# A change to a kernel

A Trainium2 kernel in raw Bass. Each change is traced through the code before it is run; then its result is given, and at the end why.

## The inputs

From the reference program:

~~~python
D_MODEL = 1024
BATCH = 1
SEQ = 256
DEPTH = 2
N_MEM = 256
D_MIX = D_MODEL
CONV_HEADS = 4
CONV_DIM = D_MIX // 4
CONV_WIDTH = 3
REC_HEADS = 4
REC_DIM = D_MIX // 2
REC_HEAD_DIM = REC_DIM // REC_HEADS
REC_EXPAND = 128
REC_FDIM = REC_HEADS * REC_EXPAND
CHUNK = 64
POOL_DIM = D_MIX - CONV_DIM - REC_DIM
POOL_WINDOWS = (2, 4, 8, 16)
POOL_GROUP = POOL_DIM // len(POOL_WINDOWS)
D_IN = 3 * CONV_DIM + 2 * REC_FDIM + 2 * REC_DIM + POOL_DIM
CA_HEADS = 4
CA_HEAD_DIM = D_MODEL // CA_HEADS
D_FF = 2816
ALPHA = (2.0 * DEPTH) ** 0.25
BETA = (8.0 * DEPTH) ** -0.25
LN_EPS = 1e-5
RMS_EPS = 1e-6
DEPTH_2 = 1
PLE_DIM = 256
LRU_WIDTH = D_MODEL
LRU_BLOCKS = 8
LRU_BLOCK = LRU_WIDTH // LRU_BLOCKS
CONV_WIDTH_2 = 4
LRU_C = 8.0
LRU_A_MIN = 0.9
LRU_A_MAX = 0.999
GLA_HEADS = 4
GLA_DK = D_MODEL // 2 // GLA_HEADS
GLA_DV = D_MODEL // GLA_HEADS
GLA_RANK = 16
GLA_TAU = 16.0
GLA_CHUNK = 64
N_EXPERTS = 32
TOP_K = 4
D_FF_2 = D_MODEL
SWIGLU_LIMIT = 7.0
SWIGLU_ALPHA = 1.702
def setup_inputs(seed=0):
    out = dict(first_inputs(seed))
    for name, value in second_inputs(seed + 1).items():
        if name != "x":
            out[name + "_2"] = value
    return out
def setup_inputs(seed=0):
    import zlib
    import numpy as np
    out = dict(_drawn_inputs(seed))
    spreads = {}
    factors = {'rec_norm_g': 4.74,
     'pool_scale': 3.691,
     'ln2_g_2': 8.66,
     'ln2_b_2': 8.146,
     'w_ple_gate_2': 23.656,
     'b_ple_gate_2': 200.0,
     'p_2': 5.97,
     'w_ple_2': 5.932}
    for name, (base, spread) in spreads.items():
        noise = np.random.default_rng([zlib.crc32(name.encode()), seed]).standard_normal(out[name].shape)
        drawn = base * np.exp(spread * noise) if base else spread * noise
        out[name] = __import__('jax').numpy.asarray(drawn.astype(out[name].dtype))
    for name, factor in factors.items():
        out[name] = (out[name] * factor).astype(out[name].dtype)
    return out
~~~

## The kernel

This version passes the check below. Parts that the changes do not touch are left out, as marked.

~~~python
from contextlib import ExitStack, contextmanager
import numpy as np
import concourse.bass as bass
from concourse import mybir
F32 = mybir.dt.float32
F32R = mybir.dt.float32r
U8 = mybir.dt.uint8
ALU = mybir.AluOpType
ACT = mybir.ActivationFunctionType
AX = mybir.AxisListType
P = 128
T = 256
TT = T // P
D = 1024
# ... lines 15 to 29 left out
CAP = 64
# ... lines 31 to 37 left out
Q, K, PR, SU, FQ, FK, AA, AX_, V, Y = 0, 1024, 2048, 3072, 4096, 5120, 6144, 7168, 7680, 9728
MEMT, KT, VM, CC, UP = 11776, 13824, 15872, 17920, 18432
PU, SA, SB, PM, TC = 8704, 18948, 19492, 20036, 20548
XC, XA, R, IG, TH = 11776, 13824, 13824, 15904, 17952
WORK = 20804
HDH, HDL, MEMH = Q, PR, MEMT
WH, XH, XL, ML = 6, 9, 10, 11
LNP = {0: KT, 1: PR, 2: KT, 3: IG, "A": IG, "B": IG}
BDOWN, BUPROWS, ROUTER, BEFORE = 5120, TH + 1024, 20000, 20256
# ... lines 47 to 66 left out
    def __init__(self, book, sem, key, unit=1):
        self.book, self.sem, self.key, self.unit = book, sem, key, unit
        self.n, self.loops = 0, []
    def add(self, name):
        self.n += 1
        assert (self.key, name) not in self.book.place, (self.key, name)
        self.book.place[self.key, name] = (self.n, tuple(self.loops))
        return self.sem
    def at(self, name, plus=0, **iters):
        if self.book.old_place is None:
            return 1
        n, loops = self.book.old_place[self.key, name]
        v = plus + n
        for loop in loops:
            per = self.book.old_per[self.key, loop]
            it = iters[loop] if loop in iters else self.book.iters[loop]
            if per and not (isinstance(it, int) and it == 0):
                v = v + it * per
        return v * self.unit
# ... lines 86 to 100 left out
class Fork:
# ... lines 102 to 104 left out
        self.most = list(self.start)
# ... lines 106 to 119 left out
    def level(self, branch, ln):
        mark = (self.name, "level")
        self.book.place[ln.key, mark + (branch,)] = (ln.n, ())
        if self.book.old_place is not None:
            most = max(self.book.old_place[ln.key, mark + (b,)][0] for b in ("few", "many"))
            if most > ln.n:
                self.eng.wait_ge(ln.sem, ln.n)
                self.eng.sem_inc(ln.sem, most - ln.n)
# ... lines 128 to 150 left out
def program(nc, book, a):
    book.iters = {}
    with ExitStack() as ctx:
# ... lines 154 to 157 left out
        with nc.sbuf_tensor("ring", [P, RING, SLOT], F32) as ring, nc.sbuf_tensor("work", [P, WORK], F32) as work:
# ... lines 159 to 162 left out
        work_halves, at = {}, 0
# ... lines 164 to 170 left out
        hn = sb("hn", [P, TT, D])
        hT = sb("hT", [P, DT, T])
        ident = sb("ident", [P, P])
        ones = sb("ones", [P, P])
# ... lines 175 to 183 left out
        small = sb("small", [P, 64])
        most = sb("most", [P, 1], mybir.dt.int32)
# ... lines 186 to 192 left out
        ps = ctx.enter_context(nc.psum_tensor("ps", [P, 8, 512], F32))
        loaded = [line(f"loaded{s}", 16) for s in range(SPARE + 2)]
        used = [line(f"used{s}") for s in range(SPARE + 2)]
        emptied = [line(f"emptied{b}") for b in range(8)]
        pe_full = line("pe_full")
        act_done = line("act_done")
        dve_done = line("dve_done")
# ... lines 200 to 202 left out
        sel_ready = line("sel_ready")
        h_ready = line("h_ready")
        x_in = [line(f"x_in{t}", 16) for t in range(TT)]
        lnp_in = line("lnp_in", 16)
# ... lines 207 to 217 left out
        def w(off, size, shape=None, **kw):
            v = work[:, off:off + size]
            return v.rearrange(shape, **kw) if shape else v
# ... lines 221 to 281 left out
        def before_ln(tag):
            n, L = tag if len(tag) == 2 else (tag[0], 0)
            return {0: ("x",) if L == 0 else (3, L - 1), 1: (0, L), 2: (1, L), 3: (2, L), "A": (3, LAYERS - 1),
                    "B": ("A",)}[n]
# ... lines 286 to 312 left out
        def _(sp):
            xin = a["x"].rearrange("a (t p) n -> p (a t) n", p=P)
            sp.dma_start(ident[:], a["c_ident"]).then_inc(x_in[0].add("ident"), 16)
            for t in range(TT):
                sp.dma_start(h[:, t, :], xin[:, t, :]).then_inc(x_in[t].add("x"), 16)
            pos, size = [0], [WH]
            def load(name, src, shape, part=P, **kw):
                s = pos[0] % size[0]
                pos[0] += 1
# ... lines 322 to 332 left out
            def load_pair(name, second, src):
                n = pos[0] % len(CELLS)
                pos[0] += 2
# ... lines 336 to 347 left out
                if s == RING:
                    sp.wait_ge(dve_done.sem, dve_done.at(("y", "g", 3)))
                elif s == RING + 2:
# ... lines 351 to 357 stand in the diff
                dst = w(lo - off, 2 * step, "p (s n) -> p s n", s=2)[:, :, off:off + SLOT]
                sp.dma_start(dst, src.rearrange("p (s n) -> p s n", s=2)).then_inc(loaded[s].sem, 16)
            def load_spare(name, second, src):
# ... lines 361 to 367 left out
            def rows(wt, k0, n=2):
                return wt.rearrange("(k p) n -> p k n", p=P)[:, k0:k0 + n, :]
            def ln_params(tag, g, b, i=0):
                at = LNP[tag[0]]
                sp.wait_ge(h_ready.sem, h_ready.at(("h", before_ln(tag))))
                for half, x in enumerate((g, b)):
                    sp.dma_start(w(at + half * D, D), x[i:i + 1, :].to_broadcast([P, D]))\
                        .then_inc(lnp_in.add((tag, half)), 16)
            def params():
# ... lines 377 to 384 left out
                for b, group in enumerate((COLS1, COLS2)):
# ... lines 386 to 496 left out
            sp.dma_start(w(BEFORE, 256), a["c_moe"].rearrange("p a n -> p (a n)")).then_inc(tables.add("before"), 16)
# ... lines 498 to 555 left out
        def _(pe):
# ... lines 557 to 560 left out
            def open_bank(b, name):
                emptied[b].add(name)
                pe.wait_ge(emptied[b].sem, emptied[b].at(name))
            def evacuated(b, name):
                pe.wait_ge(emptied[b].sem, emptied[b].at(name, 1))
# ... lines 566 to 571 left out
            def full(mm, name):
                mm.then_inc(pe_full.add(name), 1)
# ... lines 574 to 624 left out
            def transposes(tag, t, src):
                b = t_bank(tag, t)
                open_bank(b, ("T", tag, t))
                open_bank(b + 1, ("T", tag, t))
                for k in range(DT):
                    if tag != ("x",) and k == 0:
                        pe.wait_ge(dve_done.sem, dve_done.at(("hn half", tag, t)))
                    if tag != ("x",) and k == 4:
                        normed(tag, t)
                    mm = pe.transpose(ps[:, b + k // 4, (k % 4) * P:(k % 4) * P + P], src[:, t, strip(tag, k)],
                                      ident[:])
                full(mm, ("T", tag, t))
            def normed(tag, t):
                pe.wait_ge(dve_done.sem, dve_done.at(("hn", tag, t)))
# ... lines 639 to 700 left out
            def ffn(tag, before, after):
# ... lines 702 to 712 left out
                def hid(c):
                    def lhs(kk, t):
# ... lines 715 to 989 left out
            def w2o_part(j, kk, t, halves_of=(0, 1)):
                s, tok = slot_of[f"w2o{j}"], slice(t * P, t * P + P)
                if j:
                    high, low = out_high(j), ring_halves[s]
                    x_high, x_low = y_high(j)[:, kk, tok], y_low(j)[:, kk, tok]
                    terms = ((x_high, high), (x_low, high), (x_high, low))
                else:
                    terms = ((yT[:, kk, tok], ring[:, s, :]),)
                for half in halves_of:
                    o = kk * D + half * 512
                    for n, (x, wt) in enumerate(terms):
                        mm = pe.matmul(ps[:, acc_bank(after, t) + half, :], x, wt[:, o:o + 512],
# ... lines 1002 to 1010 left out
            after = ("A",)
            y_part(0)
            for t in range(TT):
                open_bank(acc_bank(after, t), "w2o")
                open_bank(acc_bank(after, t) + 1, "w2o")
# ... lines 1016 to 1018 left out
            def w2o_last(t):
                for half in range(2):
                    for kk in range(2):
                        mm = w2o_part(3, kk, t, (half,))
                    if half == 0:
                        full(mm, ("half", after, t))
# ... lines 1025 to 1030 left out
            full(w2o_last(0), ("t0", after))
# ... lines 1032 to 1035 left out
            transposes(after, 0, hn)
            release(w2o_last(1), "w2o3")
            def router(t):
                turned_copied(after, t)
                open_bank(2 * t, ("router", t))
                pe.matmul(ps[:, 2 * t, 0:32], ones[0:1, :], brout[0:1, :], start=True, stop=False)
# ... lines 1042 to 1044 left out
                full(mm, ("router", t))
            def embedding(t, half):
                b = acc_bank(after, t) + half
                open_bank(b, ("ple", t, half))
                for kk in range(2):
                    mm = pe.matmul(ps[:, b, :], w(PTURN + kk * T + t * P, P),
                                   w(V + kk * D + half * 512, 512), start=(kk == 0), stop=(kk == 1))
                full(mm, ("ple", t, half))
            pe.wait_ge(ple_in.sem, ple_in.at("wple"))
            turned_copied(after, 0)
            open_bank(1, "ptok")
            for t in range(TT):
                for kt in range(2):
                    mm = pe.transpose(ps[:, 1, kt * T + t * P:kt * T + t * P + P],
                                      w(PTOK + t * 256 + kt * P, P), ident[:])
# ... lines 1060 to 1092 stand in the diff
                        open_bank(4 + 2 * t + half, "bd")
                        mm = pe.matmul(ps[:, 4 + 2 * t + half, :], group(work, t, half)[:, GT:GT + P],
                                       group(work, t, half)[:, BDOWN:BDOWN + 512], start=True, stop=True)
                full(mm, "bd")
# ... lines 1097 to 1099 left out
            def whole_rows(name, lhs, is_first, is_last, here=False):
                s = slot_of[name] if here else arrived(name)
                for kk in range(2):
                    for t in range(TT):
                        for half in range(2):
                            mm = pe.matmul(ps[:, 4 + 2 * t + half, :], lhs(kk, t),
                                           cell(s)[:, kk * D + half * 512:kk * D + half * 512 + 512],
                                           start=(is_first and kk == 0), stop=(is_last and kk == 1))
                mm.then_inc(used[s].sem, 1)
            def gather_rows(name):
                open_bank(2, name)
                for t in range(TT):
                    for half in range(2):
                        mm = pe.matmul(ps[half * CAP:half * CAP + CAP, 2, :], work[:, GS + t * CAP:GS + t * CAP + CAP],
                                       h[:, t, half * 512:half * 512 + 512], start=(t == 0), stop=(t == TT - 1))
                full(mm, name)
            def combine(name):
                for t in range(TT):
                    for half in range(2):
                        lo = half * CAP
                        mm = pe.matmul(ps[:, 4 + 2 * t + half, :], work[lo:lo + CAP, GGT + t * P:GGT + t * P + P],
                                       work[lo:lo + CAP, YS:YS + 512], start=False, stop=False,
                                       skip_group_check=True)
                        if name == "end few":
                            full(mm, (name, t, half))
                if name != "end few":
# ... lines 1126 to 1132 stand in the diff
                            pe.matmul(ps[:, 4 + 2 * t + half, :], group(work, t, half)[:, GT:GT + P],
                                      group(spare, t, half)[:, 0, 0:512], start=False, stop=False,
                                      skip_group_check=True)
                def gate_up(ph):
                    for x in range(2):
                        open_bank(x, (ph, "gu", x))
                    def gate_up_half(k, x):
                        s = slot_of[weight(ph, "u", k)]
                        for lo, c0 in ((0, 0), (CAP, D)):
                            mm = pe.matmul(ps[lo:lo + CAP, x, :], work[:, XG + k * CAP:XG + k * CAP + CAP],
# ... lines 1143 to 1154 left out
                    for x in range(2):
                        for k in (DT - 2, DT - 1):
# ... lines 1157 to 1161 left out
                            elif k == DT - 1:
                                full(mm, (ph, "gu", 0))
                def combine_last():
                    pe.wait_ge(emptied[3].sem, emptied[3].at((TURN, "y"), 1, few=TURNS - 1))
                    pe.wait_ge(emptied[2].sem, emptied[2].at((TURN, "GT"), 1, few=TURNS - 1))
                    combine((LAST, "back"))
                def rows_turned(name, turned_name):
                    evacuated(2, name)
                    open_bank(0, turned_name)
                    for b in range(4):
                        mm = pe.transpose(ps[:, 0, b * P:b * P + P],
                                          rows_of[:, bass.ds(CH * (b // 2) + b % 2, P, step=2)], ident[:])
                    full(mm, turned_name)
                def turned(ph, x):
                    pe.wait_ge(emptied[x].sem, emptied[x].at((ph, "gu", x), 1))
                    emptied[x].add((ph, "gut", x))
                    for f in range(4):
                        mm = pe.transpose(ps[:, x, f * P:f * P + P],
                                          gut[:, bass.ds(512 * x + f, P, step=4)], ident[:])
                    full(mm, (ph, "gut", x))
                def gates_turned(ph):
                    open_bank(2, (ph, "GT"))
                    if ph == LAST:
                        pe.wait_ge(dve_done.sem, dve_done.at("last gates"))
                    for t in range(TT):
                        mm = pe.transpose(ps[:, 2, t * P:t * P + P], work[:, GG + t * P:GG + t * P + P], ident[:])
                    full(mm, (ph, "GT"))
                def down(ph):
                    open_bank(3, (ph, "y"))
                    for j in range(4):
# ... lines 1192 to 1195 left out
                        for kk in range(2):
                            f = 2 * j + kk
                            for half in range(2):
                                mm = pe.matmul(ps[half * CAP:half * CAP + CAP, 3, :],
                                               work[:, ACTS + f * CAP:ACTS + f * CAP + CAP],
                                               cell(s)[:, kk * D + half * 512:kk * D + half * 512 + 512],
                                               start=(f == 0), stop=(f == DT - 1))
                        mm.then_inc(used[s].sem, 1)
                def expert(ph):
# ... lines 1205 to 1207 left out
                    if ph != LAST:
                        pe.wait_ge(sel_ready.sem, sel_ready.at((ph, "sel")))
# ... lines 1210 to 1224 left out
                pe.wait_ge(dve_done.sem, dve_done.at("rows in"))
# ... lines 1226 to 1234 left out
            def many():
# ... lines 1236 to 1271 left out
                for t in range(TT):
                    for half in range(2):
# ... lines 1274 to 1277 left out
                        full(mm, ("end many", t, half))
                for b in range(4):
                    gate_bias("many", b)
            def gate_bias(branch, b):
# ... lines 1282 to 1284 left out
                mm = pe.matmul(ps[:, b, 0:n], ones[0:1, :], ring[0:1, row, lo:lo + n], start=True, stop=False)
                if b == 4:
                    mm.then_inc(used[row].sem, 1)
            def gate_part(b, j, last_part):
                t, lo, n = PARTS[b]
                s = slot_of[f"pg{j}"]
                for kk in range(2):
                    k, tok, strip_ = 2 * j + kk, slice(t * P, t * P + P), slice(kk * D + lo, kk * D + lo + n)
                    if split_gate(t, j):
                        high, low = ring_halves[GATE_HIGH[j]], ring_halves[s]
                        terms = [(xh, high), (xl, high), (xh, low)]
                    else:
                        terms = [(hT, ring[:, s, :])]
                    for i, (x, wt) in enumerate(terms):
                        mm = pe.matmul(ps[:, b, 0:n], x[:, k, tok], wt[:, strip_], start=False,
                                       stop=(last_part and kk == 1 and i == len(terms) - 1))
                return mm
            def gate_projection(branch):
                last = ("B", branch)
                def last_turn(t):
                    b = t_bank(last, t)
                    for x in range(2):
                        open_bank(b + x, ("T", last, t))
                        if branch == "many":
                            pe.wait_ge(dve_done.sem, dve_done.at(("hn" if x else "hn half", last, t)))
                        for k in range(4):
                            mm = pe.transpose(ps[:, b + x, k * P:k * P + P], hn[:, t, strip(last, 4 * x + k)], ident[:])
                        full(mm, ("T half", last, t, x))
                def turned_part(t, j):
# ... lines 1314 to 1316 left out
                    else:
                        b = t_bank(last, t) + j // 2
                        evacuated(b, ("T", last, t))
# ... lines 1320 to 1324 left out
                for j in (0, 2):
# ... lines 1326 to 1329 left out
                    if j == 0:
                        full(mm, ("pg plain", branch))
# ... lines 1332 to 1338 left out
                full(mm, ("pg", 0, branch))
                split_turned(1)
                for b in (2, 3, 4):
                    for j in (1, 3, 0, 2):
                        if b == 2 and split_gate(1, j):
                            low_made(j)
# ... lines 1345 to 1353 stand in the diff
            n = pe.value_load(most[0:1, 0:1])
            with pe.If(n < CAP + 1):
                few()
# ... lines 1357 to 1363 left out
        def _(act):
            def done(ins, name):
                ins.then_inc(act_done.add(name), 1)
            def mine(name):
                act.wait_ge(act_done.sem, act_done.at(name))
            def copy_out(bank, dst, src=None):
                nc.scalar.copy(dst, ps[:, bank, :] if src is None else src).then_inc(emptied[bank].sem, 1)
            def pe_group(name):
                act.wait_ge(pe_full.sem, pe_full.at(name))
            def bank_empty(b, name):
                act.wait_ge(emptied[b].sem, emptied[b].at(name, 1))
            def high(name):
                s = slot_of[name]
                act.wait_ge(loaded[s].sem, loaded[s].at(name))
                nc.scalar.copy(second_half(high_of(name)[:], name), second_half(ring[:, s, :], name))\
# ... lines 1379 to 1395 left out
            def x_high(tag, t):
# ... lines 1397 to 1400 left out
                done(nc.scalar.copy(xh[:, :, tok], hT[:, :, tok]), ("xhigh", tag, t))
            def root_table():
                nc.scalar.activation(small[:, 61:62], epsc[:, 0:1], ACT.Sqrt)
# ... lines 1404 to 1406 left out
            def ln(tag, gname, i, between=None):
                parts = tail_of(tag)
                for t in range(TT):
# ... lines 1410 to 1414 left out
                    if t == 1 and tag[0] != "A":
                        next_high(parts[1])
                    evac_T(tag, t, gname, i)
                    if tag[0] != "A":
                        x_high(tag, t)
                        next_high(parts[0 if t == 0 else 2])
            def ffn(tag):
# ... lines 1422 to 1457 left out
                for c in range(1, 11):
# ... lines 1459 to 1466 left out
                    if opening and c == 5:
                        pe_group("params")
                        nc.scalar.copy(cols[:, 0:230], ps[:, 0, 0:230])
                        nc.scalar.copy(cols[:, 256:288], ps[:, 0, 256:288]).then_inc(emptied[0].sem, 1)
# ... lines 1471 to 1495 left out
            def mix(L):
# ... lines 1497 to 1523 left out
                act.wait_ge(h_ready.sem, h_ready.at(("h", (0, L))))
# ... lines 1525 to 1625 left out
            nc.scalar.copy(work[0:16, FQ:FQ + T], ps[0:16, 0, 0:T]).then_inc(emptied[0].sem, 1)
# ... lines 1627 to 1656 left out
            act.wait_ge(h_ready.sem, h_ready.at(("h", (3, LAYERS - 1))))
# ... lines 1658 to 1684 left out
            for b in range(4, 8):
                t, half = (b - 4) // 2, b % 2
                copy_out(b, work[:, V + t * D + half * 512:V + t * D + half * 512 + 512])
# ... lines 1688 to 1690 left out
            gob = hn[:].rearrange("p t n -> p (t n)")
# ... lines 1692 to 1719 left out
            def weight_high(j):
                s = slot_of[f"w2o{j}"]
                act.wait_ge(loaded[s].sem, loaded[s].at(f"w2o{j}"))
                done(nc.scalar.copy(out_high(j), ring[:, s, :]), ("out high", j))
            def rounded(j):
                act.wait_ge(dve_done.sem, dve_done.at(("y", "g", 1 if j == 1 else 3)))
                done(nc.scalar.copy(y_high(j), yT[:, 2 * j:2 * j + 2, :]), ("y high", j))
# ... lines 1727 to 1737 left out
            ln(("A",), ("ln1_g_2", "ln1_b_2"), 0, turned_p)
            for t in range(TT):
                act.wait_ge(dve_done.sem, dve_done.at(("rmax", t)))
                done(nc.scalar.activation(work[:, GATES + t * 32:GATES + t * 32 + 32],
                                          work[:, LOGIT + t * 32:LOGIT + t * 32 + 32], ACT.Exp,
                                          bias=small[:, 40 + t:41 + t]), ("rexp", t))
            pe_group("bup")
            nc.scalar.copy(w(BUP, 512, "p (i r) -> p r i", r=4), ps[:, 3, :].rearrange("p (r i) -> p r i", r=4))\
                .then_inc(emptied[3].sem, 1)
            def embedded(t, half):
                pe_group(("ple", t, half))
                copy_out(acc_bank(("A",), t) + half, w(PLE + t * D + half * 512, 512))
# ... lines 1750 to 1758 stand in the diff
                    copy_out(0, w(XG, 512, "p (x b c) -> p b x c", x=2, b=4),
                             ps[:, 0, :].rearrange("p (b x c) -> p b x c", b=4, x=2))
                def expert(ph):
                    pe_group((ph, "gu", 0))
# ... lines 1763 to 1774 left out
                    pe_group((ph, "GT"))
                    nc.scalar.copy(w(GGT, 256), ps[:, 2, 0:256]).then_inc(emptied[2].sem, 1)
                    slot_used(act, weight(ph, "d", 3))
                    copy_out(3, w(YS, 512))
# ... lines 1779 to 1784 stand in the diff
                    for i in range(1, LAST):
                        expert(i)
                expert(LAST)
            def many():
                def expert(ph):
                    for j in range(4):
                        act.wait_ge(emptied[2 * (j % 2)].sem, emptied[2 * (j % 2)].at((ph, "all", "g", j), 1))
# ... lines 1792 to 1797 stand in the diff
                        expert(i)
                expert(LAST)
            def gated(branch):
                last = ("B", branch)
# ... lines 1802 to 1811 left out
                def pg_high(j):
# ... lines 1813 to 1815 left out
                    done(nc.scalar.copy(ring_halves[GATE_HIGH[j]][:], ring[:, s, :]), ("pg high", j, branch))
# ... lines 1817 to 1820 left out
                def turned_high(t):
                    for b in range(2):
                        bank_empty(t_bank(last, t) + b, ("T", last, t))
                    done(nc.scalar.copy(gate_halves(xh, t), gate_halves(hT, t)), ("gate high", t, branch))
# ... lines 1825 to 1834 left out
                nc.scalar.activation(small[:, 62:63], epsc[:, 0:1], ACT.Sigmoid)
                for b, (t, lo, n) in enumerate(PARTS):
                    pe_group(("pg", b if t else 0, branch))
                    done(nc.scalar.activation(w(SGB + t * D + lo, n), ps[:, b, 0:n], ACT.Sigmoid),
                         ("gate", t, lo, branch))
            act.wait_ge(dve_done.sem, dve_done.at("most"))
            fork = Fork(book, act, "experts", [act_done])
            n = act.value_load(most[0:1, 0:1])
            with act.If(n < CAP + 1):
# ... lines 1844 to 1852 left out
        def _(dve):
            v = nc.vector
            links = [0]
            def done(ins, name):
                ins.then_inc(dve_done.add(name), 1)
            def link(ins):
                links[0] += 1
                name = ("link", links[0])
                ins.then_inc(dve_done.add(name), 1)
                dve.wait_ge(dve_done.sem, dve_done.at(name))
            def mine(name):
                dve.wait_ge(dve_done.sem, dve_done.at(name))
            def pe_group(name):
                dve.wait_ge(pe_full.sem, pe_full.at(name))
            def act_event(name):
                dve.wait_ge(act_done.sem, act_done.at(name))
            def bank_empty(b, name, **iters):
                dve.wait_ge(emptied[b].sem, emptied[b].at(name, 1, **iters))
# ... lines 1871 to 1908 left out
            def ln(tag, gname, i, alpha, between=None):
                parts = tail_of(tag)
                dve.wait_ge(h_ready.sem, h_ready.at(("h", before_ln(tag))))
# ... lines 1912 to 2236 left out
            for lv, nm in enumerate(("go2", "go3", "mb0", "mb1", "mb2", "mb3", "ga0"), 2):
# ... lines 2238 to 2246 left out
                if lv == 8:
                    mine("scan")
# ... lines 2249 to 2256 left out
            mine(("mb", 3))
# ... lines 2258 to 2263 left out
            for j in range(2):
                mine(("ga", j))
                times("ma", j)
            for j in range(4):
# ... lines 2268 to 2276 left out
                link(v.tensor_tensor(x, x, hn[:].rearrange("p t n -> p (t n)")[:, 512 * j:512 * j + 512], ALU.mult))
                if j >= 2:
                    mine(("ga", j))
                    times("ma", j)
                mine(("ma", j))
# ... lines 2282 to 2295 left out
            def best(t):
                lg, top, at = w(LOGIT + 32 * t, 32), w(TOP + 16 * t, 8), w(TOP + 16 * t + 8, 8)
                chosen = w(CHOSEN + 32 * t, 32)
                pe_group(("router", t))
                v.tensor_copy(lg, ps[:, 2 * t, 0:32]).then_inc(emptied[2 * t].sem, 1)
                bank_empty(2 * t, ("router", t))
                link(v.max(top, lg))
                done(v.tensor_scalar(small[:, 40 + t:41 + t], w(TOP + 16 * t, 1), -1.0, None, ALU.mult), ("rmax", t))
                link(v.max_index(top_at[:, t, :], top, lg))
                link(v.tensor_copy(at, top_at[:, t, :]))
                link(v.tensor_scalar(chosen, w(IOTA, 32), w(TOP + 16 * t + 8, 1), None, ALU.is_equal))
                for j in range(1, TOPK):
                    ins = v.scalar_tensor_tensor(out=chosen, in0=w(IOTA, 32), scalar=w(TOP + 16 * t + 8 + j, 1),
                                                 in1=chosen, op0=ALU.is_equal, op1=ALU.add)
                    if j < TOPK - 1:
                        link(ins)
                return ins
# ... lines 2313 to 2324 stand in the diff
            link(v.tensor_reduce(small[:, 42:44], w(GATES, 64, "p (t e) -> p t e", t=TT), AX.X, ALU.add))
            link(v.reciprocal(small[:, 42:44], small[:, 42:44]))
            for t in range(TT):
                x = work[:, GATES + 32 * t:GATES + 32 * t + 32]
                ins = v.tensor_scalar(x, x, small[:, 42 + t:43 + t], None, ALU.mult)
# ... lines 2330 to 2342 stand in the diff
                for b in range(4, 8):
# ... lines 2344 to 2359 stand in the diff
                    for t in range(TT):
                        pos, _, gate = of_expert(e, t)
                        ins = v.tensor_scalar(w(GG + t * P, P), w(IOTA, P), pos, gate, ALU.is_equal, ALU.mult)
                    if ph == LAST:
                        done(ins, "last gates")
                    else:
                        select(e + 1, (ph, "sel"))
                    for x in range(2):
                        pe_group((ph, "gut", x))
                        bg, bu = (at_expert(e * 16, BUP + o + 4 * x, 4).rearrange("p (f o) -> p f o", o=1)
                                  .broadcast_to([P, 4, CAP]) for o in (0, 8))
# ... lines 2371 to 2373 left out
                        link(v.tensor_tensor(tiles(gh), gu[:, :, 0:CAP], bg, ALU.add))
                        done(v.tensor_scalar(gh, gh, LIMIT, None, ALU.min), (ph, "gh", x))
                        v.tensor_tensor(tiles(uh), gu[:, :, CAP:P], bu, ALU.add).then_inc(emptied[x].sem, 1)
                        bank_empty(x, (ph, "gut", x))
                        link(v.tensor_scalar(uh, uh, LIMIT, -LIMIT, ALU.min, ALU.max))
                        link(v.scalar_tensor_tensor(out=uh, in0=uh, scalar=1.0, in1=gh, op0=ALU.add, op1=ALU.mult))
# ... lines 2380 to 2386 stand in the diff
                        bank_empty(b, ("ple", 1 - t, half))
                        ins = v.tensor_scalar(ps[:, b, :], h[:, t, half * 512:half * 512 + 512], ALPHA2, None, ALU.mult)
                done(ins, "rows in")
                expert(HEAD, 0)
                with counted(book, dve, "few", TURNS, [dve_done, sel_ready], "e") as e:
                    for i in range(1, LAST):
                        expert(i, e * TURN + i)
                expert(LAST, EXPERTS - 1)
# ... lines 2395 to 2401 stand in the diff
                    gh, uh, sg = (w(o, 512) for o in (GH, UH, SG))
                    if j:
                        mine((ph, "act", j - 1))
                    pe_group((ph, "all", "g", j))
                    for kk in range(2):
                        ins = v.tensor_scalar(gh[:, kk * T:kk * T + T], ps[:, g, kk * T:kk * T + T],
                                              at_expert(e * 16, BUP + 2 * j + kk), LIMIT, ALU.add, ALU.min)
# ... lines 2409 to 2413 left out
                    for kk in range(2):
                        ins = v.tensor_scalar(uh[:, kk * T:kk * T + T], ps[:, g + 1, kk * T:kk * T + T],
                                              at_expert(e * 16, BUP + 8 + 2 * j + kk), LIMIT, ALU.add, ALU.min)
# ... lines 2417 to 2423 left out
                def expert(ph, e):
# ... lines 2425 to 2427 left out
                    for t in range(TT):
                        for half in range(2):
                            b = 4 + 2 * t + half
                            x = hn[:, t, half * 512:half * 512 + 512]
                            v.scalar_tensor_tensor(out=x, in0=ps[:, b, :], scalar=at_expert(e, GATES + 32 * t),
# ... lines 2433 to 2440 left out
            def finish(branch):
                last = ("B", branch)
                def joined(t, half):
# ... lines 2444 to 2446 left out
                    v.scalar_tensor_tensor(out=hn[:, t, c], in0=h[:, t, c], scalar=ALPHA2, in1=ps[:, b, :],
# ... lines 2448 to 2451 left out
                def rows_kept(t):
                    if branch == "many":
                        mine(("hn", last, t))
# ... lines 2455 to 2457 left out
                def statistics(t):
                    for half in range(2):
                        b = 4 + 2 * t + half
                        if branch == "many":
                            dve.wait_ge(emptied[b].sem, emptied[b].at(("T", last, t)))
                            ins = v.bn_stats(stat[:, t, half, :], hn[:, t, half * 512:half * 512 + 512])
# ... lines 2464 to 2525 left out
                for t in range(TT):
                    rows_kept(t)
                    link(v.tensor_tensor(h[:, t, :], hn[:, t, :], ring[:, s, 0:D], ALU.mult))
                    done(v.tensor_tensor(h[:, t, :], h[:, t, :], ring[:, s, D:2 * D], ALU.add), ("h", last, t))
                for t, lo, n in PARTS:
                    mine(("h", last, t))
                    act_event(("gate", t, lo, branch))
                    x = w(SGB + t * D + lo, n)
                    link(v.tensor_tensor(x, x, w(PLE + t * D + lo, n), ALU.mult))
                    y = h[:, t, lo:lo + n]
                    done(v.tensor_tensor(y, y, x, ALU.add), ("out", t, lo, branch))
            dve.wait_ge(h_ready.sem, h_ready.at(("h", ("A",))))
            fork = Fork(book, dve, "experts", [dve_done])
            n = dve.value_load(most[0:1, 0:1])
            with dve.If(n < CAP + 1):
# ... lines 2541 to 2550 left out
        def _(pool):
            g = nc.gpsimd
            def done(ins, name):
                ins.then_inc(pool_done.add(name), 1)
            def link(ins):
                name = ("link", pool_done.n)
                ins.then_inc(pool_done.add(name), 1)
                pool.wait_ge(pool_done.sem, pool_done.at(name))
            def residual(tag):
                at = LNP[tag[0]]
# ... lines 2561 to 2571 stand in the diff
            pool.wait_ge(x_in[1].sem, x_in[1].at("x"))
            pool.sem_inc(h_ready.add(("h", ("x",))), 1)
            pool.wait_ge(dve_done.sem, dve_done.at("zeros"))
            for L in range(LAYERS):
# ... lines 2576 to 2609 left out
            residual(("A",))
GATES4 = 512
LOGIT, CHOSEN, GATES, GT, POS, GS, GG, TOP = 0, 64, 128, 192, 448, 640, 768, 20512
IOTA = BEFORE + P
# ... lines 2614 to 2623 left out
def constants():
# ... lines 2625 to 2633 left out
    return {"c_ident": np.eye(P, dtype=np.float32), "c_mask": mask,
            "c_moe": np.stack([(s < t).astype(np.float32), np.broadcast_to((t % CAP).astype(np.float32), (P, P))], 1),
# ... lines 2636 to 2642 left out
    for _ in range(3):
# ... lines 2644 to 2651 left out
~~~

## The check

Each version is built for the chip and then run in the instruction-level simulator with its race detector on. The run must end, and the outputs must be finite and agree with the reference within bounds. A version can fail by a data race, a semaphore race, a deadlock, NaN or inf, wrong values, a read of memory that it has not written, or a refusal by the build. The simulator fills memory that was never written with NaN and refuses most reads of bytes that still belong to an earlier tile. The race detector takes semaphore waits and drains, with what follows from them, as order. Queue order serves between TensorE's matmuls and transposes, except in the row-tile case below; on another engine it does not order a compute instruction's write after an earlier compute instruction's read, whatever the distance. It also counts as data races, when nothing orders them, two engines on one PSUM bank and 32-partition quadrant, reads included; two matmuls from different row tiles of one tiling mode into one bank and quadrant; and two Pool instructions in which different Q7 cores both read or both write the same 16 partitions, the cores being counted from each operand's start partition. A wait on an engine's compute instruction covers its earlier compute instructions. Most reads of SBUF or PSUM bytes last written under another tensor's name are refused, padding included.

## Change 1, to the kernel above

~~~diff
--- before.py
+++ after.py
@@ -351,7 +351,6 @@
                     slot_used(sp, "w2o3")
                 else:
                     sp.wait_ge(h_ready.sem, h_ready.at(("h", ("A",))))
-                    sp.wait_ge(dve_done.sem, dve_done.at("rows"))
                     sp.wait_ge(pe_full.sem, pe_full.at(("ple", 1, 1)))
                 lo, step = EXTRA[s - RING], EXTRA[s2 - RING] - EXTRA[s - RING]
                 off = max(0, lo + 2 * step - WORK)
@@ -1060,33 +1059,33 @@
             full(mm, "ptok")
             pe.wait_ge(tables.sem, tables.at("all"))
             router(0)
+            transposes(after, 1, hn)
             evacuated(1, "ptok")
             embedding(0, 0)
-            transposes(after, 1, hn)
-            embedding(0, 1)
             router(1)
             open_bank(3, "bup")
             for r in range(4):
                 mm = pe.transpose(ps[:, 3, r * P:r * P + P], work[:, bass.ds(BUPROWS + r, P, step=4)], ident[:])
             full(mm, "bup")
-            embedding(1, 0)
-            open_bank(0, "pos")
-            pe.wait_ge(dve_done.sem, dve_done.at("chosen"))
             chosen = [work[:, CHOSEN + 32 * t:CHOSEN + 32 * t + 32] for t in range(TT)]
             before = w(BEFORE, P)
-            for o, terms in ((64, [(ones[:], chosen[0]), (ones[:], chosen[1])]), (0, [(before, chosen[0])]),
-                             (32, [(ones[:], chosen[0]), (before, chosen[1])])):
-                for i, (lhs, rhs) in enumerate(terms):
-                    mm = pe.matmul(ps[:, 0, o:o + 32], lhs, rhs, start=(i == 0), stop=(i == len(terms) - 1))
-            full(mm, "pos")
-            embedding(1, 1)
-            open_bank(1, "gT")
-            pe.wait_ge(dve_done.sem, dve_done.at("gates"))
-            full(pe.transpose(ps[:, 1, 0:P], w(GATES4, P), ident[:]), "gT")
+            def counts(t):
+                if t == 0:
+                    open_bank(0, "pos")
+                pe.wait_ge(dve_done.sem, dve_done.at(("chosen", t)))
+                terms = ((64, ones[:]), (32, ones[:]), (0, before)) if t == 0 else ((64, ones[:]), (32, before))
+                for o, lhs in terms:
+                    mm = pe.matmul(ps[:, 0, o:o + 32], lhs, chosen[t], start=((t, o) == (0, 64)), stop=(o == 0 or t == 1),
+                                   skip_group_check=True)
+                full(mm, ("pos", t))
+            counts(0)
+            embedding(0, 1)
+            counts(1)
+            embedding(1, 0)
             def group(tile, t, half):
                 return tile[32 * (2 * t + half):32 * (2 * t + half) + 32]
             def expert_biases():
-                evacuated(1, "gT")
+                evacuated(3, "gT")
                 pe.wait_ge(bias_in.sem, bias_in.at("bdown"))
                 for t in range(TT):
                     for half in range(2):
@@ -1126,7 +1125,7 @@
                     full(mm, name)
             def few():
                 def last_biases():
-                    evacuated(1, "gT")
+                    evacuated(3, "gT")
                     pe.wait_ge(bias_in.sem, bias_in.at("last"))
                     for t in range(TT):
                         for half in range(2):
@@ -1345,9 +1344,12 @@
                         mm = gate_part(b, j, j == 2)
                     full(mm, ("pg", b, branch))
             pe.wait_ge(h_ready.sem, h_ready.at(("h", ("A",))))
-            pe.wait_ge(dve_done.sem, dve_done.at("rows"))
             pe.wait_ge(sel_ready.sem, sel_ready.at("sel0"))
             gather_rows("xg0")
+            embedding(1, 1)
+            open_bank(3, "gT")
+            pe.wait_ge(dve_done.sem, dve_done.at("gates"))
+            full(pe.transpose(ps[:, 3, 0:P], w(GATES4, P), ident[:]), "gT")
             pe.wait_ge(dve_done.sem, dve_done.at("most"))
             lines = emptied + [pe_full]
             fork = Fork(book, pe, "experts", lines)
@@ -1750,9 +1752,10 @@
             embedded(0, 0)
             embedded(0, 1)
             embedded(1, 0)
-            pe_group("gT")
-            nc.scalar.copy(w(GT, P), ps[:, 1, 0:P]).then_inc(emptied[1].sem, 1)
-            embedded(1, 1)
+            def last_embedded():
+                embedded(1, 1)
+                pe_group("gT")
+                nc.scalar.copy(w(GT, P), ps[:, 3, 0:P]).then_inc(emptied[3].sem, 1)
             def few():
                 def columns_back(name):
                     pe_group(name)
@@ -1779,6 +1782,7 @@
                 pe_group("xg0")
                 copy_out(2, rows_of)
                 columns_back("xgt0")
+                last_embedded()
                 act.wait_ge(bias_in.sem, bias_in.at("bdown"))
                 expert(HEAD)
                 with counted(book, act, "few", TURNS, [act_done], "e"):
@@ -1792,6 +1796,7 @@
                         done(nc.scalar.activation(w(SG, 512), w(GH, 512), ACT.Sigmoid, scale=SIG_ALPHA), (ph, "sg", j))
                 pe_group("xg0")
                 act.sem_inc(emptied[2].sem, 1)
+                last_embedded()
                 expert(HEAD)
                 with counted(book, act, "many", TURNS, [act_done], "e"):
                     for i in range(1, LAST):
@@ -2313,12 +2318,31 @@
             def first_half():
                 dve.wait_ge(tables.sem, tables.at("all"))
             ln(("A",), ("ln1_g_2", "ln1_b_2"), 0, ALPHA2, first_half)
-            link(best(0))
-            mine(("hn", ("A",), 1))
-            dve.wait_ge(lnp_in.sem, lnp_in.at((("A",), 1)))
-            done(v.tensor_tensor(h[:, 1, :], hn[:, 1, :], w(LNP["A"], D), ALU.mult), "scaled")
-            done(best(1), "chosen")
-            mine("chosen")
+            done(best(0), ("chosen", 0))
+            done(best(1), ("chosen", 1))
+            def at_expert(i, at, n=1):
+                return work[:, bass.ds(i + at, n)] if not isinstance(i, int) else work[:, at + i:at + i + n]
+            def of_expert(i, o):
+                return [at_expert(i, at + 32 * o) for at in (POS, CHOSEN, GATES)]
+            def select_rows(i, t):
+                pos, chosen, _ = of_expert(i, t)
+                return v.tensor_scalar(w(GS + t * CAP, CAP), w(IOTA, CAP), pos, chosen, ALU.is_equal, ALU.mult)
+            def select(i, name):
+                for t in range(TT):
+                    ins = select_rows(i, t)
+                ins.then_inc(sel_ready.add(name), 1)
+            def counted_rows(t):
+                pe_group(("pos", t))
+                link(v.tensor_copy(w(POS + 32 * t, 32), ps[:, 0, 32 * t:32 * t + 32]))
+            counted_rows(0)
+            mine(("chosen", 0))
+            select_rows(0, 0)
+            counted_rows(1)
+            mine(("chosen", 1))
+            select_rows(0, 1).then_inc(sel_ready.add("sel0"), 1)
+            v.tensor_reduce(small[:, 44:45], ps[:, 0, 64:96], AX.X, ALU.max).then_inc(emptied[0].sem, 1)
+            bank_empty(0, "pos")
+            done(v.tensor_copy(most[:], small[:, 44:45]), "most")
             for t in range(TT):
                 act_event(("rexp", t))
             link(v.tensor_tensor(w(GATES, 64), w(GATES, 64), w(CHOSEN, 64), ALU.mult))
@@ -2330,13 +2354,6 @@
             link(ins)
             done(v.tensor_copy(w(GATES4, P, "p (t h e) -> p t h e", t=TT, h=2),
                                w(GATES, 64, "p (t h e) -> p t h e", t=TT, h=1).broadcast_to([P, TT, 2, 32])), "gates")
-            mine("scaled")
-            done(v.tensor_tensor(h[:, 1, :], h[:, 1, :], w(LNP["A"] + D, D), ALU.add), "rows")
-            pe_group("pos")
-            link(v.tensor_reduce(small[:, 44:45], ps[:, 0, 64:96], AX.X, ALU.max))
-            done(v.tensor_copy(most[:], small[:, 44:45]), "most")
-            v.tensor_copy(w(POS, 64), ps[:, 0, 0:64]).then_inc(emptied[0].sem, 1)
-            bank_empty(0, "pos")
             mine("gates")
             bank_empty(3, "bup")
             def biases_out():
@@ -2344,16 +2361,6 @@
                     t, half = (b - 4) // 2, b % 2
                     v.tensor_copy(hn[:, t, half * 512:half * 512 + 512], ps[:, b, :]).then_inc(emptied[b].sem, 1)
                 link(v.memset(small[:, 63:64], 0.0))
-            def at_expert(i, at, n=1):
-                return work[:, bass.ds(i + at, n)] if not isinstance(i, int) else work[:, at + i:at + i + n]
-            def of_expert(i, o):
-                return [at_expert(i, at + 32 * o) for at in (POS, CHOSEN, GATES)]
-            def select(i, name):
-                for t in range(TT):
-                    pos, chosen, _ = of_expert(i, t)
-                    ins = v.tensor_scalar(w(GS + t * CAP, CAP), w(IOTA, CAP), pos, chosen, ALU.is_equal, ALU.mult)
-                ins.then_inc(sel_ready.add(name), 1)
-            select(0, "sel0")
             def few():
                 def expert(ph, e):
                     dve.wait_ge(pe_full.sem, pe_full.at((ph, "gut", 0), -1))
@@ -2380,7 +2387,7 @@
                         dve.wait_ge(act_done.sem, act_done.at((ph, "sig", x)))
                         done(v.tensor_tensor(w(ACTS + 256 * x, 256), uh, w(SG + 256 * x, 256), ALU.mult),
                              (ph, "acts", x))
-                mine("rows")
+                dve.wait_ge(h_ready.sem, h_ready.at(("h", ("A",))))
                 for t in range(TT):
                     for half in range(2):
                         b = 4 + 2 * t + half
@@ -2395,7 +2402,6 @@
             def many():
                 pe_group("bd")
                 dve.wait_ge(h_ready.sem, h_ready.at(("h", ("A",))))
-                mine("rows")
                 biases_out()
                 def swish(ph, e, j):
                     g = 2 * (j % 2)
@@ -2561,11 +2567,11 @@
                 pool.wait_ge(lnp_in.sem, lnp_in.at((tag, 1)))
                 if tag[0] not in ("A", "B"):
                     pool.wait_ge(dve_done.sem, dve_done.at(("xlow", tag, 1)))
-                for t in range(1 if tag[0] == "A" else TT):
+                for t in range(TT):
                     pool.wait_ge(dve_done.sem, dve_done.at(("hn", tag, t)))
                     link(g.tensor_tensor(h[:, t, :], hn[:, t, :], w(at, D), ALU.mult))
                     ins = g.tensor_tensor(h[:, t, :], h[:, t, :], w(at + D, D), ALU.add)
-                    if t == 1 or tag[0] == "A":
+                    if t == 1:
                         ins.then_inc(h_ready.add(("h", tag)), 1)
                 pool.wait_ge(h_ready.sem, h_ready.at(("h", tag)))
             pool.wait_ge(x_in[0].sem, x_in[0].at("x"))
~~~

### Trace

1. The hunks, in diff order.
- SP `load_pair`: drops the wait on `"rows"`, keeping `h_ready` and `("ple", 1, 1)`.
- PE tail: `transposes(after, 1, hn)` moves ahead of `embedding(0, 0)`. One "pos" group becomes `counts(0)` and `counts(1)`, both in bank 0. `embedding(1, 1)` and "gT" leave this place, and "gT" moves from bank 1 to bank 3.
- PE `expert_biases` and `last_biases`: `evacuated(1, "gT")` becomes `evacuated(3, "gT")`.
- PE before the fork: the "rows" wait goes. `embedding(1, 1)` and "gT" now follow `gather_rows("xg0")`.
- ACT: `last_embedded` is called after `columns_back("xgt0")` in few and after the xg0 increment in many.
- DVE router: "scaled" and "rows" are removed, `("chosen", t)` is signalled per token tile, `counted_rows(t)` and `select_rows(0, t)` are added, and "most" is made earlier.
- DVE: the old pos block and the old select are removed, and `mine("rows")` becomes a wait on `h_ready` in few and goes in many.
- Pool `residual`: tag "A" now runs both `t`.

2. Pool and the removed "rows". Before, DVE wrote `h[:, 1, :]` and signalled "rows"; now Pool writes both halves and increments `h_ready` at `t == 1`. Does any reader of `h[:, 1, :]` miss that? SP waits `h_ready.at(("h", ("A",)))` and so does PE before `gather_rows`. DVE few waits it explicitly, and so does DVE many. Pool waits `("hn", tag, t)` for each `t`, and its mult reaches its add through `link`. Each removed wait has a stronger `h_ready` in its place, so this closes.

3. Values in bank 0. `counts(0)` issues (64, ones), (32, ones), (0, before) with `chosen[0]`. `start=((t, o) == (0, 64))` is true only for the first. The Trainium skill's PSUM page says `first_mm` clears the bits of the whole 2 KiB bank on the written quadrants, and that later matmuls without it overwrite where the bit is clear.
- Columns 64:96 are written by the starting matmul.
- Columns 32:64 and 0:32 have clear bits and are overwritten.
- `counts(1)` adds ones·chosen[1] to 64:96 and before·chosen[1] to 32:64.
- The totals are 64: both tiles; 0: before·chosen[0]; 32: ones·chosen[0] + before·chosen[1].

These equal the old three groups, so the arithmetic is right.

4. Opening bank 0. `open_bank(0, "pos")` runs once, at `t == 0`, after the router(0) copy that increments `emptied[0]`. One increment answers it, on the `tensor_reduce`. DVE then waits `bank_empty(0, "pos")` before it copies `small[:, 44:45]` into `most`, which also serves as the link for `small`. The count per opening is one for one.

5. Is bank 0 free of PE while DVE reads it? DVE in order: `done(best(0), ("chosen", 0))`, `done(best(1), ("chosen", 1))`, then `counted_rows(0)`, which is `pe_group(("pos", 0))` and `v.tensor_copy(w(POS + 32 * t, 32), ps[:, 0, 32 * t:32 * t + 32])`. For t = 0 that reads columns 0:32 of bank 0 on all 128 partitions.

PE in order: `counts(0)`, whose last matmul increments ("pos", 0); `embedding(0, 1)`; then `counts(1)`. The only wait in `counts(1)` is `dve_done.at(("chosen", 1))`; its `open_bank` is guarded by `t == 0` and is skipped. The two matmuls then write columns 64:96 and 32:64 of bank 0 on all four quadrants.

6. Does ("chosen", 1) order the DVE copy before `counts(1)`? It is incremented by the last instruction of `best(1)`, which stands ahead of `counted_rows(0)` on DVE. If ("chosen", 0) has count c, ("chosen", 1) comes at a later count, and the link of `counted_rows(0)` comes at the one after it. PE waits only for ("chosen", 1), so it can go on with the copy not yet begun or still running. In the other direction the copy waits for ("pos", 0), which covers `counts(0)` only; ("pos", 1) is waited for in `counted_rows(1)`, after the copy.

7. Could `embedding(0, 1)` between them carry the order? Its wait is `open_bank(acc_bank(after, 0) + 1, ("ple", 0, 1))`, on the emptying of that bank's earlier use. In the old text this call stood before "pos" was even opened, and PE issued it with no dependence on a pos result. The earlier use of that bank is therefore not emptied by anything that follows ("pos", 0). It also cannot be bank 0 itself: an opening of bank 0 there would have to wait for the pos evacuation, which comes after ("pos", 1), while `counts(1)` stands behind it. No printed line gives PE knowledge of the DVE copy.

8. Does reading other columns excuse it? The columns are disjoint, 0:32 against 32:96, so the copied values would be right if taken alone. The check counts two engines on one bank and quadrant as a race, reads included. The PSUM page says a TensorE write and a VectorE read of one bank × quadrant collide even at disjoint columns. The suspicion stands: bank 0, quadrants 0 to 3, the PE write of `counts(1)` against the DVE read of `counted_rows(0)`.

9. The remaining places. "gT" in bank 3 opens after "bup", which ACT empties before the `embedded` calls; `last_embedded` empties it again, and both bias readers wait on bank 3. On ACT, `last_embedded` comes after the "xg0" copy; PE issues `embedding(1, 1)` and "gT" after `gather_rows("xg0")` and before the fork, so ACT's wait can be met. The place of `expert_biases` is on lines left out.

10. DVE reuse. `select_rows(0, 0)` reads POS after the link and CHOSEN after `mine(("chosen", 0))`; `select_rows(0, 1)` likewise with tile 1. Its increment of `sel_ready` covers the earlier select, since a wait on an engine's compute instruction covers its earlier compute instructions. These accesses are ordered.

11. Weighing. Values, counts and the moved waits hold on the printed lines. The one fault is the unordered pair on bank 0. It does not hang and is present whatever the data, because no wait joins the two instructions on any schedule. The forecast is that the race detector reports a PSUM bank conflict between `counts(1)` and the copy in `counted_rows(0)`.

Verdict before the run: it fails with a data race (chance of passing: 5 in 100).

### Result

The version failed with a data race.

~~~text
PsumBankConflict: PSUM bank conflict (core 0): PE WRITE(ps) and the earlier DVE READ(ps) both use PSUM bank 0, partitions 0-31, and nothing orders them: the earlier instruction is DVE instruction #1056 and engine PE is only synchronized with DVE instructions through #1055.
Prior Instruction I-15929 : DVE TensorCopy wait:S[pe_full]>=155 out=[dt.float32@work_set+448:[[20804, 128], [1, 32]]] in=[dt.float32@ps_set:[[4096, 128], [1, 32]]]  update:S[dve_done]++1
Current Instruction I-10079 :  PE Matmult wait:S[dve_done]>=409 out=[dt.float32@ps_set+64:[[4096, 128], [1, 32]]] in=[dt.float32@work_set+96:[[20804, 128], [1, 32]], dt.float32@ones_set:[[128, 128], [1, 128]]] start_tensor_calc=False stop_tensor_calc=True tile_size=(128, 128) tile_position=(0, 0) 
~~~

## Trying a fix

Steps 5 to 8 found it: PE I-10079, waiting `dve_done` 409, is the `counts(1)` write at column 64; DVE I-15929, #1056, is the `counted_rows(0)` copy, beyond #1055. A repair must make `counts(1)` wait for that copy under a nameable event.

~~~diff
--- before.py
+++ after.py
@@ -1073,4 +1073,6 @@
                 if t == 0:
                     open_bank(0, "pos")
+                else:
+                    pe.wait_ge(dve_done.sem, dve_done.at(("pos out", 0)))
                 pe.wait_ge(dve_done.sem, dve_done.at(("chosen", t)))
                 terms = ((64, ones[:]), (32, ones[:]), (0, before)) if t == 0 else ((64, ones[:]), (32, before))
@@ -2334,5 +2336,6 @@
             def counted_rows(t):
                 pe_group(("pos", t))
-                link(v.tensor_copy(w(POS + 32 * t, 32), ps[:, 0, 32 * t:32 * t + 32]))
+                done(v.tensor_copy(w(POS + 32 * t, 32), ps[:, 0, 32 * t:32 * t + 32]), ("pos out", t))
+                mine(("pos out", t))
             counted_rows(0)
             mine(("chosen", 0))
~~~

The copy keeps one increment and its own wait, so `dve_done` counts stay put, and `counts(1)` now starts after the read of bank 0. No cycle arises: the copy needs only ("pos", 0) and `best(1)`, whose router PE issued earlier. The second copy is followed by the reduce that empties bank 0. The remaining risk is the place of `last_embedded` against left-out lines of `few`, where a deadlock may have been hidden. Chance of passing: 77 in 100.

The patched version passed the check.

The pass confirms that the read of bank 0 is ordered before `counts(1)` and that no deadlock, guessed at from left-out lines of `few`, arose on the branch the run took; the patched version was not run on a chip. It cures the fault: `counts(1)` waits for that copy, and since the copy follows `best(1)` on DVE, the ("chosen", 1) wait becomes redundant. It gives up the overlap of copy and second write. The repair did not have to be a wait in `counts(1)`: delaying the first copy until ("pos", 1) would also serve, but then `select_rows(0, 0)` too would come after that signal.

## Why change 1 failed

The check's bank-and-quadrant rule decides the case, disjoint columns included. Before the change all the sums preceded one "pos" signal, DVE read only after it, and PE's next opening of bank 0 waited for the emptying.

By the Trainium skill's PSUM page such an overlap raises `PSUM_COLLISION`, and a colliding read mostly gets wrong data, so `POS` could come back wrong on a chip.

The trace in hindsight. Steps 5 and 6 decided it, and step 8 named the right rule. Step 3's sums, recounted, match the old groups, and the passing run agrees with them.

Step 7 rested on `acc_bank`, which is left out, and inferred from the old order that `embedding(0, 1)` brings no such wait; the message settles that. Step 9 left the place of `expert_biases` open; the patched version passed, so no deadlock follows from it on the branch that the run took. No second fault showed.

To carry over. When two engines use one PSUM bank and quadrant, as when a group is split so that DVE reads the first part and PE then writes the second, check that a wait orders the two accesses, in either direction; separate columns of one bank and quadrant do not make the pair safe.
